# A change to a kernel

A Trainium2 kernel in raw Bass. Each change is traced through the code before it is run; then its result is given, and at the end why.

## The inputs

From the reference program:

~~~python
D_MODEL = 1024
BATCH = 1
SEQ = 512
DEPTH = 2
HEAD_DIM = 64
ROPE_DIM = HEAD_DIM // 4
ROPE_THETA = 500000.0
Q_BLOCK = 128
LN_EPS = 1e-5
DIFF_HEADS = 4
NSA_HEADS = 8
NSA_KV_HEADS = 2
NSA_CMP_LEN = 32
NSA_CMP_STRIDE = 16
NSA_CMP_HIDDEN = 256
NSA_SEL_LEN = 64
NSA_TOPK = 8
NSA_WINDOW = 512
NSA_Q_BLOCK = 64
NSA_N_BRANCH = 3
NSA_BIG = 1e4
NEG = -1e30
FOX_HEADS = D_MODEL // HEAD_DIM
FOX_WIDTH = FOX_HEADS * HEAD_DIM
D_FF = 4 * D_MODEL
ALPHA = (2 * DEPTH) ** 0.25
BETA = (8 * DEPTH) ** -0.25
N_EVEN = (DEPTH + 1) // 2
N_ODD = DEPTH // 2
DIFF_QK = DIFF_HEADS * 2 * HEAD_DIM
DIFF_V = DIFF_HEADS * 2 * HEAD_DIM
NSA_Q = NSA_HEADS * HEAD_DIM
NSA_KV = NSA_KV_HEADS * HEAD_DIM
EVEN_SPLITS = (DIFF_QK, DIFF_QK, DIFF_V, NSA_Q, NSA_KV, NSA_KV, NSA_KV, NSA_KV, NSA_KV, NSA_KV, NSA_HEADS * NSA_N_BRANCH)
EVEN_COLS = sum(EVEN_SPLITS)
EVEN_MIX = DIFF_V + NSA_Q
ODD_SPLITS = (FOX_WIDTH, FOX_WIDTH, FOX_WIDTH, FOX_HEADS)
ODD_COLS = sum(ODD_SPLITS)
DEPTH_2 = 1
def setup_inputs(seed=0):
    out = dict(first_inputs(seed))
    for name, value in second_inputs(seed + 1).items():
        if name != "x":
            out[name + "_2"] = value
    return out
def setup_inputs(seed=0):
    import zlib
    import numpy as np
    out = dict(_drawn_inputs(seed))
    spreads = {}
    factors = {'diff_subln': 23.651,
     'nsa_pe': 30.325,
     'nsa_cmp_b1': 56.516,
     'ctx_2': 8.0,
     'c_ctx_2': 8.0,
     'b_ada_2': 4.245,
     'ssd_conv_b_2': 8.0,
     'ssd_dt_bias_2': 3.251,
     'ssd_d_2': 35.161,
     'ssd_norm_w_2': 4.602,
     'pool_scale_2': 8.0,
     'ln1_b_2': 2.776,
     'ffn_conv_b_2': 8.0,
     'ln2_b_2': 2.852,
     'nsa_cmp_w1': 2.95}
    for name, (base, spread) in spreads.items():
        noise = np.random.default_rng([zlib.crc32(name.encode()), seed]).standard_normal(out[name].shape)
        drawn = base * np.exp(spread * noise) if base else spread * noise
        out[name] = __import__('jax').numpy.asarray(drawn.astype(out[name].dtype))
    for name, factor in factors.items():
        out[name] = (out[name] * factor).astype(out[name].dtype)
    return out
~~~

## The kernel

This version passes the check below. Parts that the changes do not touch are left out, as marked.

~~~python
import math
from contextlib import ExitStack
import numpy as np
import concourse.bass as bass
from concourse import mybir
F32 = mybir.dt.float32
F32R = mybir.dt.float32r
ALU = mybir.AluOpType
ACT = mybir.ActivationFunctionType
AX = mybir.AxisListType
P = 128
D = 1024
S = 512
TT = S // P
KT = D // P
# ... lines 16 to 33 left out
def shape_constants():
    half = 8
# ... lines 36 to 94 left out
        self.total, self.base, self.before, self.own = {}, {}, {}, {}
    def add(self, stage, **counts):
        self.before[stage] = dict(self.total)
        for what, n in counts.items():
            self.base[stage, what] = self.total.get(what, 0)
            self.own[stage, what] = n
            self.total[what] = self.total.get(what, 0) + n
# ... lines 102 to 105 left out
def build(nc, A, out, debug=None):
    where = A["where"]
    st = Stages()
    st.add("proj0", quarters=24, act=24)
# ... lines 110 to 123 stand in the diff
    st.add("out2", quarters=8, dve=8, ln=40, std=8, norm=4)
    st.add("x5", tr=8)
    st.add("ffn2", quarters=88, act=44, hidden=22, dve=8, ln=28, std=4)
# ... lines 127 to 131 left out
    MLPS = ("mlp0", "mlp1")
# ... lines 133 to 150 left out
    for stage, order in LN_ORDER.items():
        assert len(order) == {"out2": 40, "mlp1": 52, "ln_ctx": 12}.get(stage, 28)
    NORMS = ("out0", "mlp0", "out1", "mlp1", "out2", "ffn2")
    UPS, UNITS = 32, 16
    NORMAL = {"mlp0": 8, "mlp1": 10}
    LINEAR = [("U", c) for c in range(6)]
# ... lines 157 to 166 left out
    AT = {x: n for n, x in enumerate(LINEAR)}
# ... lines 168 to 170 left out
    for kind, u in SPLITS[FIRST_SUM:]:
        STAGED += [(kind, u)] if kind != "C" else []
        STAGED += [("C", u - 6)] if kind == "S" and u >= 6 else [("C", u + 8)] if kind == "C" and 2 <= u < 8 else []
    MLP_STAGED, MLP_ENDS = len(STAGED), 4
    C_ROWS = (1, 2, 0, 3)
    HELD_IN = {"mlp0": {8: (0, 1), 9: (4, 3), 10: (8, 5), 11: (None, 4), 12: (None, 5), 13: (None, 6), 14: (12, 7), 15: (None, 7)},
               "mlp1": {10: (4, 3), 11: (8, 5), 12: (None, 6), 13: (None, 7), 14: (None, 8), 15: (None, 9)}}
    LAST_PASS = {"mlp0": (13, 11, 12, 15, 8, 9, 10, 14), "mlp1": (12, 14, 15, 13, 10, 11)}
    ADA_SUM_BEHIND = {6: 0, 9: 1, 12: 2, 15: 3, 19: 4, 22: 5, 25: 6, 28: 7}
    ADA_TURN_BEHIND = {17: 0, 30: 1}
# ... lines 181 to 187 stand in the diff
        step = [c for c, (j, ks) in ADA_STEPS.items() if j == job and k in ks][0]
        ADA_LOAD_BEHIND.setdefault(min(step + 4, UPS - 1), []).append(load)
    FFN = ffn_order()
    UP_AT = {m: n for n, (kind, m) in enumerate(FFN) if kind == "up"}
    DVE_LOWS = FFN.index(("down1", 2))
    DOWN_AT = {(kind, k): n for n, (kind, k) in enumerate(FFN) if kind != "up"}
    SPLIT0, TILE0, at, tiles_at = {}, {}, 0, 0
    for stage, n, n_tiles in (("proj0", 24, 6), ("out0", 8, 6), ("mlp0", MLP_QUARTERS, 0), ("proj1", 28, 6), ("out1", 8, 6), ("mlp1", MLP_QUARTERS, 0), ("w_in", 20, 3), ("out2", 8, 6),
# ... lines 196 to 212 left out
    with ctx:
# ... lines 214 to 217 left out
        def sem(name):
            return ctx.enter_context(nc.semaphore(name))
# ... lines 220 to 231 left out
        XT = sb("XT", [P, KT, S])
        ring = sb("ring", [P, 2, 4096])
# ... lines 234 to 251 left out
        scratch = wide[:, 26:28, :].rearrange("p a b -> p (a b)")
# ... lines 253 to 278 left out
        G = [pb(f"G{i}") for i in range(4)]
        TR = [pb(f"TR{i}") for i in range(2)]
        OB = [pb(f"OB{i}") for i in range(2)]
# ... lines 282 to 291 left out
        x_in = [sem(f"x_tile_{t}_in") for t in range(TT)]
        xt_in = [sem(f"x_features_{n}_in") for n in range(4)]
# ... lines 294 to 297 left out
        quarters = sem("slab_quarters_used")
        act_out = sem("psum_emptied_by_scalar")
        dve_out = sem("psum_emptied_by_vector")
# ... lines 301 to 314 left out
        w_lo = sem("weight_low_parts")
        xt_hi = sem("xt_high_parts")
        up_in = [sem(f"up_weights_{n}_in") for n in range(4)]
        down_in = [sem(f"down_weights_{n}_in") for n in range(3)]
# ... lines 319 to 324 stand in the diff
        raw_sums = sem("down_weight_sums")
        hid_sums = sem("hidden_block_sums")
        staged_h = sem("hidden_block_high_parts")
        staged_l = sem("hidden_block_low_parts")
# ... lines 329 to 417 left out
        def high_split(act, stage, n, first=False):
# ... lines 419 to 421 left out
            elif stage in MLPS:
                act.wait_ge(up_in[n], 16 * ((15 if n < 2 else 1) * MLPS.index(stage) + 1))
# ... lines 424 to 431 left out
            nc.scalar.activation(quarter_part(weights(stage, n)[0], stage, n), quarter_part(raw_quarter(stage, n), stage, n), ACT.Copy).then_inc(w_hi, 1)
        def low_split(eng, tt_, stage, n):
            Q = SPLIT0[stage] + n
            eng.wait_ge(w_hi, Q + 1)
            wh, wl = weights(stage, n)
            tt_(out=quarter_part(wl, stage, n), in0=quarter_part(raw_quarter(stage, n), stage, n), in1=quarter_part(wh, stage, n), op=ALU.subtract).then_inc(w_lo, 1)
        def turn_bank(t, h, stage=None):
# ... lines 439 to 444 left out
        def tile_wait(eng, stage, n0, slab_, t):
            if t < TT - 1:
                eng.wait_ge(tile_done, TILE0[stage] + (TT - 1) * slab_ + t + 1)
            else:
                eng.wait_ge(quarters, st(stage, "quarters") + n0 + 4)
        def n_quarters(stage):
            return len(FFN)
        def hid(c):
            return wide[:, c, :]
# ... lines 454 to 457 left out
        def quarters_in(eng, stage, n):
            eng.wait_ge(quarters, st(stage, "quarters") + n)
# ... lines 460 to 476 left out
        def staged_at(stage, x, u):
            return MLPS.index(stage) * MLP_STAGED + STAGED.index((x, u)) + 1
        def block_high(act, stage, x, u):
# ... lines 480 to 484 left out
            elif x == "B":
                act.wait_ge(hid_sums, 4 * (UNITS * i + u + 1))
                quarters_in(act, stage, AT["U", UPS - 1] + 1 if u < 3 else AT["D", UNITS - 1] + 1 if u == 3 else AT["B", u - 4] + 1)
                src, dst = both(wide, u, 256), pair_of(staged_pair(x, u)[0])
            elif x == "S":
                act.wait_ge(hid_sums, 4 * (UNITS * i + u + 1))
                quarters_in(act, stage, AT["U", UPS - 1] + 1 if u < 4 else AT["S", u - 4] + 1)
                src, dst = unit(u)[:, 0, :], staged_pair(x, u)[0]
            else:
                act.wait_ge(hid_last, UNITS * i + u + 1)
                act.wait_ge(staged_l, staged_at(stage, "S", u))
                src, dst = unit(u)[:, 1:3, :], unit_r(u)[:, 0::3, :]
            nc.scalar.activation(dst, src, ACT.Copy).then_inc(staged_h, 1)
        def block_low(dve, stage, x, u):
            dve.wait_ge(staged_h, staged_at(stage, x, u))
# ... lines 500 to 505 left out
            nc.vector.tensor_tensor(out=lo, in0=src, in1=hi, op=ALU.subtract).then_inc(staged_l, 1)
# ... lines 507 to 510 left out
        def down_count(stage, u):
            i = MLPS.index(stage)
            return 16 * (i + 1 if u == 14 else 8 * i + 8 if u == 15 else (7 if u % 2 else 8) * i + u // 2 + 1)
        def mlp_raw(kind, u):
            if kind == "U":
                r = u if u < 4 else u % 2
                return ring[:, 1, r * 1024:(r + 1) * 1024]
            if kind == "D":
                return raw_down(u)[:, 0:1024]
# ... lines 520 to 526 stand in the diff
            i = MLPS.index(stage)
            if kind == "U":
                eng.wait_ge(up_in[u % 2], 16 * (15 * i + u // 2))
            elif kind == "D":
                eng.wait_ge(down_in[down_slot(u)], down_count(stage, u))
            elif kind == "B":
                eng.wait_ge(first_sums_in[u % 3], 16 * ((6, 5, 5)[u % 3] * i + u // 3 + 1))
            elif kind == "S":
                eng.wait_ge(sixth_sums_in[u % 2], 16 * (8 * i + u // 2 + 1))
            else:
                eng.wait_ge(last_sums_in[u % 8], 32 * (2 * i + u // 8 + 1))
        def mlp_weights(stage, kind, u):
            if kind == "S":
                r = 0 if u == UNITS - 1 else 3
                return [x[:, r, 512 * (u % 2):512 * (u % 2) + 512] for x in (Wh, Wl)]
            if kind == "C" and u >= NORMAL[stage]:
# ... lines 543 to 546 left out
            else:
                r = C_ROWS[u % 4] if kind == "C" else u % 3 if kind == "B" else 3 if (kind, u) == ("D", 15) else AT[kind, u] % 4
# ... lines 549 to 559 left out
        def mlp_high(act, stage, kind, u):
            mlp_landed(act, stage, kind, u)
            quarters_in(act, stage, weights_free(stage, kind, u))
            nc.scalar.activation(mlp_weights(stage, kind, u)[0], mlp_raw(kind, u), ACT.Copy).then_inc(w_hi, 1)
        def mlp_low(dve, stage, kind, u):
            dve.wait_ge(w_hi, SPLIT0[stage] + SPLIT_AT[kind, u] + 1)
            wh, wl = mlp_weights(stage, kind, u)
            nc.vector.tensor_tensor(out=wl, in0=mlp_raw(kind, u), in1=wh, op=ALU.subtract).then_inc(w_lo, 1)
        P1B, P2B = (TR[0], TR[1]), (OB[0], OB[1])
        P7B, P5B, P6B = (G[0], G[1]), (G[2], G[3]), P2B
# ... lines 570 to 624 left out
        def context_bank(n):
            bank, half = ((0, 0), (0, 1), (1, 0), (1, 1), (0, 0), (1, 0), (2, 0))[n]
# ... lines 627 to 717 left out
        def stage_high(act, n):
# ... lines 719 to 722 left out
            for x, src in ((0, QT), (2, KTT)):
                nc.scalar.activation(staged(n)[:, x, :], src[:, n, :], ACT.Copy).then_inc(staged_hi, 1)
        def fox_scalar(act):
# ... lines 726 to 733 left out
            def scale(n):
                act.wait_ge(pair_rec, 4 * n + 4)
                for e in range(2):
                    p = pair_scores(n, e, 3)
                    nc.scalar.activation(p, p, ACT.Copy, scale=rsp[:, n % 2, 3, e:e + 1]).then_inc(pair_scaled_act, 1)
            def mixed_high(n):
# ... lines 740 to 742 left out
                nc.scalar.activation(mixed(n)[0], OB[n % 2][:, :], ACT.Copy).then_inc(mix_hi, 1)
# ... lines 744 to 1172 left out
        def even_gpsimd(gp):
# ... lines 1174 to 1186 left out
            def normed_low(i):
                gp.wait_ge(even_normed_hi, i + 1)
                hi, lo = mixed(i)
                tt(out=lo, in0=wide[:, 8 + i, :], in1=hi, op=ALU.subtract).then_inc(even_normed_lo, 1)
# ... lines 1191 to 1298 left out
        def modulated_low(eng, tt_, stage, t, halves=(0, 1)):
            for h in halves:
                eng.wait_ge(xt_hi, X_HIGH[stage] + high_place(stage, t, h))
                x = [y[:, 4 * h:4 * h + 4, t * P:(t + 1) * P] for y in (XTl, XTh)]
                tt_(out=x[0], in0=modulated(stage, t, h).rearrange("p (b c) -> p b c", b=4), in1=x[1], op=ALU.subtract).then_inc(tr_out, 1)
# ... lines 1304 to 1312 left out
        def gpsimd_second(gp, gain_bias):
            tt = nc.gpsimd.tensor_tensor
            for h in range(2):
                b = slice(4 * h, 4 * h + 4)
                gp.wait_ge(s_twoa, A2.of(f"cth{h}"))
                gp.wait_ge(quarters, st("mlp1", "quarters") + AT["C", 9] + 1)
# ... lines 1319 to 1383 left out
            def low_hidden(p):
                if 0 <= p < 22:
                    gp.wait_ge(hid_hi, h0 + p + 1)
                    y = SUMS[2 * (p % 2)].rearrange("p (a n) -> p a n", a=2)
                    tt(out=hidden_both(HALF[1], p), in0=y, in1=hidden_both(HALF[0], p), op=ALU.subtract).then_inc(hidden, 1)
# ... lines 1389 to 1399 left out
        def tensor_second(pe, stage_start, slab_wait, token_slab, token_slab_by_tile, normalized, first_quarters):
            mm_, tr_ = nc.tensor.matmul, nc.tensor.transpose
            Q0, q0, v = SPLIT0["w_in"], st("w_in", "quarters"), st("mlp1", "dve")
# ... lines 1403 to 1408 left out
            def main_product(n, c=slice(0, S)):
                w = halves_of(n)
# ... lines 1411 to 1422 stand in the diff
            main_product(1, slice(0, 2 * P))
            for n in (2, 3):
# ... lines 1425 to 1528 left out
            def chunk_states(c, x, *free):
                pe.wait_ge(s_two, V2.of(f"xm{c}{x}"))
                for eng, name in free:
                    pe.wait_ge(*((s_two, V2.of(name)) if eng == "V" else (s_twoa, A2.of(name))))
# ... lines 1533 to 1927 left out
        def vector_second(dve, down_wait, layer_norm, first_half):
# ... lines 1929 to 2109 left out
            def gated_residual(x, ps, g, at, alpha=ALPHA_2):
                dve.wait_ge(dve_out, at + (st("out2", "dve") - 1))
                tt(out=ogf, in0=ps, in1=g, op=ALU.mult).then_inc(res_steps, 1)
                dve.wait_ge(res_steps, at)
                stt(out=x, in0=x, scalar=alpha, in1=ogf, op0=ALU.mult, op1=ALU.add).then_inc(dve_out, 1)
# ... lines 2115 to 2120 left out
            def modulated_second(t):
# ... lines 2122 to 2131 left out
                tt(out=lo, in0=y, in1=hi, op=ALU.subtract).then_inc(tr_out, 1)
# ... lines 2133 to 2168 left out
        def _(sp):
            def features(n):
                sp.dma_start(x_raw[:, 2 * n:2 * n + 2, :], A["x_features"][:, 2 * n:2 * n + 2, :]).then_inc(xt_in[n], 16)
            def raw_chunks(first, last, ahead):
                with sp.Fori(0, (last - first) // 2) as i:
                    for s in range(2):
                        sp.wait_ge(w_lo, i * 4 + (2 * first + 2 * s - 2 + ahead))
                        sp.wait_ge(xt_in[0], 16)
                        sp.dma_start(ring[:, 1, s * 2048:(s + 1) * 2048], A["chunks"][bass.ds(i * 2 + (first + s), 1), :, :].rearrange("o p c -> p (o c)")).then_inc(raw_in[s], 16)
            def raw_chunk(c):
                sp.dma_start(ring[:, 1, (c % 2) * 2048:(c % 2 + 1) * 2048], A["chunks"][c]).then_inc(raw_in[c % 2], 16)
            def mlp_loads(stage, start):
                i, Q, q = MLPS.index(stage), SPLIT0[stage], st(stage, "quarters")
                scratch = A["down_sums"][i]
                def up(c):
                    sp.dma_start(mlp_raw("U", c), A["ups"][i, c]).then_inc(up_in[c if c < 4 else c % 2], 16)
# ... lines 2185 to 2193 left out
                def down(u):
                    if u == 0:
                        sp.wait_ge(w_lo, Q + 4)
                    elif u == 1:
                        sp.wait_ge(ln_dve, LN_PLACE[NORMS[NORMS.index(stage) - 1], "bi", TT - 1])
# ... lines 2199 to 2205 left out
                def low_made(x):
                    sp.wait_ge(w_lo, Q + SPLIT_AT[x] + 1)
                def first_sums(u):
                    if u < 2:
                        low_made(("U", UPS - 2 + u))
                    elif u == 2:
                        sp.wait_ge(quarters, q + AT["U", UPS - 1] + 1)
                    else:
                        low_made(("B", u - 3))
                    sp.wait_ge(sums_stored[down_slot(u)], down_count(stage, u))
                    sp.dma_start(mlp_raw("B", u), scratch[u, :, 1024:2048]).then_inc(first_sums_in[u % 3], 16)
                def sixth_sums(u):
# ... lines 2218 to 2230 stand in the diff
                        low_made(("C", u - 8))
                    x = mlp_raw("C", u)
                    sp.dma_start(x[:, 0:512], scratch[u, :, 512:1024]).then_inc(last_sums_in[u % 8], 16)
# ... lines 2234 to 2299 left out
            sp.dma_start(ring[:, 1, :], A["slabs"][1]).then_inc(slab_in[1], 16)
# ... lines 2301 to 2313 left out
            mlp_loads("mlp0", lambda: sp.wait_ge(even_scored, 8 * N_EVEN))
# ... lines 2315 to 2317 left out
            mlp_loads("mlp1", lambda: sp.wait_ge(pair_scored, 8 * N_FOX))
            raw_chunks(RAW0["w_in"] // 2 + 2, RAW0["out2"] // 2, SPLIT0["w_in"] - RAW0["w_in"])
            sp.wait_ge(w_lo, SPLIT0["out2"])
            sp.dma_start(ring[:, 1, 0:2048], A["slabs"][SLAB["dft"][0], :, 0:2048]).then_inc(slab_in[1], 16)
# ... lines 2322 to 2331 left out
        def _(gp):
# ... lines 2333 to 2358 left out
            def block_sums(stage, gain):
                tt, i = nc.gpsimd.tensor_tensor, MLPS.index(stage)
                def weight_sums(u):
                    n, x = 4 * (UNITS * i + u), raw_down(u)
                    b11, b21, b12, b22 = (x[:, c:c + 512] for c in (0, 512, 1024, 1536))
                    gp.wait_ge(down_in[down_slot(u)], down_count(stage, u))
                    tt(out=b22, in0=b22, in1=b12, op=ALU.subtract).then_inc(raw_sums, 1)
                    gp.wait_ge(raw_sums, n + 1)
                    tt(out=b12, in0=b12, in1=b11, op=ALU.subtract).then_inc(raw_sums, 1)
                    gp.wait_ge(w_lo, SPLIT0[stage] + SPLIT_AT["D", u] + 1)
                    gp.wait_ge(raw_sums, n + 2)
                    tt(out=b11, in0=b22, in1=b11, op=ALU.add).then_inc(raw_sums, 1)
                    gp.wait_ge(raw_sums, n + 3)
# ... lines 2372 to 2383 stand in the diff
                    tt(out=a21, in0=a11, in1=a21, op=ALU.add).then_inc(hid_last, 1)
                if stage == "mlp1":
                    gpsimd_inputs(gp)
            block_sums("mlp0", lambda: gain_bias(1, A["ln_gain"][0, 1, :], A["ln_bias"][0, 1, :]))
# ... lines 2388 to 2402 left out
        def _(pe):
            def slab_wait(s, pairs=0):
                pe.wait_ge(slab_in[s % 2], pairs * 16 + 16 * (s // 2 + 1))
            def stage_start(stage):
# ... lines 2407 to 2410 left out
                if v:
                    pe.wait_ge(dve_out, v)
# ... lines 2413 to 2419 stand in the diff
                    elif t == 2 and stage == "x5":
                        pe.wait_ge(tr_out, base + 3 + h)
# ... lines 2422 to 2429 left out
            def normalized(before, stage, t):
                if stage in ("x4", "x5"):
                    pe.wait_ge(ln_norm, st(before, "norm") + t + 1)
# ... lines 2433 to 2436 left out
            def first_quarters(before, tr_stage, stage, first_tile, outs):
# ... lines 2438 to 2441 left out
                for c in (slice(0, 2 * P), slice(2 * P, S)):
                    if c.start:
                        pe.wait_ge(tr_out, st(tr_stage, "tr") + 8)
                    for m, o in enumerate(outs):
                        if c.start == 0:
                            pe.wait_ge(dve_out, st.before[stage]["dve"] + m - 3)
# ... lines 2448 to 2523 left out
                pe.wait_ge(ada_copied, part + 1)
                nc.tensor.transpose(G[3][:, P:2 * P], ADA_SUM[1][:, 0:P], ident).then_inc(ada_turned, 1)
# ... lines 2526 to 2532 stand in the diff
                    for t in range(2):
                        mm = nc.tensor.transpose(TR[(b // 2) % 2][:, (b % 2) * CTX + t * P:(b % 2) * CTX + (t + 1) * P], ctok[:, t, b * P:(b + 1) * P], ident)
                    if b % 2:
                        mm.then_inc(tr_ready, 1)
            def mlp_products(stage, ada, after):
                Q, a, v = SPLIT0[stage], st(stage, "act"), st(stage, "dve")
                def block(bank, t, left, right, first, last):
# ... lines 2540 to 2548 left out
                def ready(kind, x, u):
                    pe.wait_ge(w_lo, Q + SPLIT_AT[kind, u] + 1)
                    pe.wait_ge(staged_l, staged_at(stage, x, u))
# ... lines 2552 to 2582 left out
                def sixth(u):
                    ready("S", "S", u)
                    if u == 0:
                        pe.wait_ge(dve_out, v + 2)
# ... lines 2587 to 2600 left out
                def third(u, ts, last=False):
                    ready("C", "C", u)
                    for t in ts:
                        mm = block(P3B[t], t, last_left(u, 1), rights("C", u, 1), u == 0, last)
                    return mm
                def fourth(u, ts, last=False):
                    ready("C", "C", u)
                    for t in ts:
# ... lines 2609 to 2621 stand in the diff
                for t in range(2):
                    for u in range(normal, UNITS):
                        mm = third(u, (t,), u == UNITS - 1)
                    mm.then_inc(prod_done, 1)
                    after(t)
                for u in range(normal, UNITS):
                    mm = fourth(u, (0,), u == UNITS - 1)
# ... lines 2629 to 2651 left out
            hid = wide[:, 28, :]
# ... lines 2653 to 2660 left out
            def cmp_turn():
                pe.wait_ge(s_smalla, SMALLA["hid"])
# ... lines 2663 to 2706 left out
            pe.wait_ge(tr_out, st("x2", "tr") + 8)
# ... lines 2708 to 2716 left out
        def _(act):
# ... lines 2718 to 2742 left out
            def split_copy(stage, t):
                base = st(stage, "tr")
                for h in range(2):
                    act.wait_ge(tr_ready, base + 2 * t + h + 1)
                    nc.scalar.activation(XTh[:, 4 * h:4 * h + 4, t * P:(t + 1) * P], turn_bank(t, h)[:, :].rearrange("p (b c) -> p b c", b=4),
                                         ACT.Copy).then_inc(xt_hi, 1)
# ... lines 2749 to 2776 left out
            def mlp_scalar(stage):
                q, a = st(stage, "quarters"), st(stage, "act")
                done = 4
                for c in range(UPS):
# ... lines 2781 to 2789 left out
                    act.wait_ge(quarters, q + AT["U", c] + 1)
                    if c == UPS - 1:
                        block_high(act, stage, "B", 0)
                    nc.scalar.activation(hid(c), G[3 if c == 3 else c if c < 3 else (c - 1) % 3][:, :], ACT.Relu).then_inc(act_out, 1)
                    act.wait_ge(act_out, a + c + 1)
                    nc.scalar.activation(hid(c), hid(c), ACT.Square).then_inc(hid_made, 1)
                mlp_high(act, stage, "D", 15)
                block_high(act, stage, "0", 15)
                for kind, u in SPLITS[FIRST_SUM:]:
                    mlp_high(act, stage, kind, u)
                    if kind != "C":
                        block_high(act, stage, kind, u)
                    if kind == "S" and u >= 6:
# ... lines 2803 to 2808 stand in the diff
                            root(0)
                            root(1)
                        elif (kind, u) == ("B", 12):
                            apply(0, ctok)
                            apply(1, ctok)
                        elif (kind, u) == ("C", 9):
                            act.wait_ge(s_two, V2.of("mod3"))
                            modulate_context(0)
                        elif (kind, u) == ("C", 12):
                            modulate_context(1)
            for n in range(4):
                act.wait_ge(xt_in[n], 16)
                for k in (2 * n, 2 * n + 1):
                    nc.scalar.activation(XTh[:, k, :], x_raw[:, k, :], ACT.Copy).then_inc(xt0_hi, 1)
# ... lines 2823 to 2825 left out
            for g in range(24):
# ... lines 2827 to 2849 left out
                nc.scalar.activation(dst_ap, G[g % 4][:, 0:dst_ap.free_size()], ACT.Copy, scale=scale).then_inc(act_out, 1)
# ... lines 2851 to 2856 left out
            def cmp_hidden_out():
                act.wait_ge(quarters, st("cmp", "quarters") + 8)
                nc.scalar.activation(wide[:, 28, :], OB[1][:, :], ACT.Copy).then_inc(s_smalla, 1)
# ... lines 2860 to 2864 left out
            def cmp_tanh():
                act.wait_ge(gelu_steps, 3)
                nc.scalar.activation(scratch[:, 768:1016], scratch[:, 768:1016], ACT.Tanh, scale=math.sqrt(2 / math.pi)).then_inc(s_smalla, 1)
# ... lines 2868 to 2880 left out
            for g in range(24):
# ... lines 2882 to 2894 left out
                nc.scalar.activation(o, G[(g + 1) % 4][:, :], ACT.Copy, scale=sc_).then_inc(act_out, 1)
# ... lines 2896 to 2913 left out
        def _(dve):
# ... lines 2915 to 2925 left out
            def residual(stage, alpha, h, t):
                tile_wait(dve, stage, 4 * h, h, t)
                nc.vector.scalar_tensor_tensor(out=X[:, t, h * 512:(h + 1) * 512], in0=X[:, t, h * 512:(h + 1) * 512], scalar=alpha,
                                               in1=BANKS[1 - h][t][:, :], op0=ALU.mult, op1=ALU.add).then_inc(dve_out, 1)
            def first_half(stage, t, residual_of):
                residual_of(t)
                dve.wait_ge(dve_out, st.total_until(stage, "dve", 7 - t))
# ... lines 2933 to 2964 left out
            def xt_low_tile(stage, done, t):
                for h in range(2):
                    dve.wait_ge(xt_hi, done + 2 * t + h + 1)
                    x = [y[:, 4 * h:4 * h + 4, t * P:(t + 1) * P] for y in (XTl, XTh)]
                    nc.vector.tensor_tensor(out=x[0], in0=turn_bank(t, h)[:, :].rearrange("p (b c) -> p b c", b=4), in1=x[1],
                                            op=ALU.subtract).then_inc(tr_out, 1)
            def between(stage, done, early):
                if early:
                    return {("ga", t): (lambda t=t: xt_low_tile(stage, done, t - 1)) for t in (1, 2)}
                return {("ga", 3): lambda: (xt_low_tile(stage, done, 0), xt_low_tile(stage, done, 1))}
            def down_wait(stage, t):
                if t < TT - 1:
# ... lines 2977 to 2986 stand in the diff
                V2.do("csz", nc.vector.memset(CS2.bitcast(F32), 0.0))
                V2.do("roz", nc.vector.memset(ROWOF.bitcast(F32), 0.0))
                dve.wait_ge(s_two, V2.of("roz"))
                for n in range(4):
                    r = slice(32 * n, 32 * n + 32)
                    V2.do(f"ro{n}", nc.vector.tensor_copy(ROWOF[r, 0, :], ident[r, 32 * n:32 * n + 16]))
                    V2.do(f"rm{n}", nc.vector.tensor_scalar(ROWOF[r, 1, :], ident[r, 32 * n:32 * n + 16], -1.0, None, ALU.mult))
                V2.do("idr", nc.vector.tensor_copy(IDENTR, ident))
                for x, mask in enumerate(("upper", "lower")):
                    V2.do(f"nev{x}", nc.vector.tensor_scalar(NEVER[:, x, :], tab(mask), -1.0, 1.0e30, ALU.add, ALU.mult))
            def hidden_sums(stage, u):
                tt, n = nc.vector.tensor_tensor, 4 * (UNITS * MLPS.index(stage) + u)
                a11, a21 = hid(2 * u)[:, 0:256], hid(2 * u)[:, 256:512]
                a12, a22 = hid(2 * u + 1)[:, 0:256], hid(2 * u + 1)[:, 256:512]
                dve.wait_ge(staged_l, staged_at(stage, "0", u))
                tt(out=a22, in0=a21, in1=a22, op=ALU.add).then_inc(hid_sums, 1)
                dve.wait_ge(hid_sums, n + 1)
                tt(out=a21, in0=a11, in1=a21, op=ALU.subtract).then_inc(hid_sums, 1)
                dve.wait_ge(hid_sums, n + 2)
                tt(out=a11, in0=a22, in1=a11, op=ALU.subtract).then_inc(hid_sums, 1)
                dve.wait_ge(hid_sums, n + 3)
                tt(out=a12, in0=a12, in1=a11, op=ALU.subtract).then_inc(hid_sums, 1)
# ... lines 3009 to 3014 stand in the diff
                        ins = nc.vector.scalar_tensor_tensor(out=x, in0=x, scalar=alpha, in1=bank[:, :], op0=ALU.mult, op1=ALU.add)
                    else:
                        ins = nc.vector.tensor_tensor(out=x, in0=x, in1=bank[:, :], op=sign)
                    ins.then_inc(dve_out, 1)
                def early(t, half, n):
                    dve.wait_ge(dve_out, v + n)
                    nc.vector.bn_stats(stat[:, t, half, :], X[:, t, half * 512:(half + 1) * 512]).then_inc(ln_dve, 1)
                done = 4
                for c in range(UPS):
# ... lines 3024 to 3027 left out
                    while c and done <= min(AT["U", c] + 3, AT["B", 0]):
# ... lines 3029 to 3032 left out
                    elif c % 2 and c >= 5:
                        hidden_sums(stage, (c - 5) // 2)
                    if c in ADA_COPY:
                        ada_copy(ada + ADA_COPY[c])
                    if c in ADA_MOVE:
# ... lines 3038 to 3048 stand in the diff
                        block_low(dve, stage, kind, u)
                    if kind == "S" and u >= 6:
                        block_low(dve, stage, "C", u - 6)
                    if kind == "C" and 2 <= u < 8:
                        block_low(dve, stage, "C", u + 8)
                    if (kind, u) == ("B", 3):
                        quarters_in(dve, stage, AT["D", 15] + 1)
                        for t in range(2):
# ... lines 3057 to 3065 stand in the diff
                    elif (kind, u) == ("B", 8) and stage == "mlp1":
                        dve.wait_ge(s_ctx, 16)
                        layer_norm("ln_ctx", EPS_2, src=ctok, ops=slice(0, 10))
# ... lines 3069 to 3109 stand in the diff
                def own(op, t):
                    dve.wait_ge(ln_dve, LN_PLACE[stage, op, t])
                started = LN_ORDER[stage][:TT] == EARLY
                for op, t in LN_ORDER[stage][TT if started or stage in MLPS else 0:][ops]:
# ... lines 3114 to 3118 left out
                    if op in ("s0", "s1"):
# ... lines 3120 to 3122 left out
                        elif (h or not started) and not mark and residual_of is not None:
# ... lines 3124 to 3127 left out
                            if stage == "out2":
                                dve.wait_ge(dve_out, st("out2", "dve") + MIX_AT[h, t])
                            else:
                                dve.wait_ge(dve_out, st.total_until(stage, "dve", (TT - 1 - t) if started else 2 * (TT - 1 - t) + 1 - h))
# ... lines 3132 to 3170 left out
            for n in range(4):
                for k in (2 * n, 2 * n + 1):
                    dve.wait_ge(xt0_hi, k + 1)
                    nc.vector.tensor_tensor(out=XTl[:, k, :], in0=x_raw[:, k, :], in1=XTh[:, k, :], op=ALU.subtract).then_inc(xt0_lo, 1)
# ... lines 3175 to 3258 left out
            def least_cmp(i):
                r = slice(8 * i, 8 * i + 8)
                step(nc.vector.tensor_reduce(pcm[:, 0, r], pcv[:, r, :], AX.X, ALU.min))
                step(nc.vector.tensor_tensor(out=pcv[:, r, :], in0=pcv[:, r, :], in1=pcm[:, 0, r].unsqueeze(2).to_broadcast([P, 8, N_CMP]), op=ALU.subtract), wait=False)
# ... lines 3263 to 3281 left out
            xt_low_tile("x2", 8, 2)
            xt_low_tile("x2", 8, 3)
# ... lines 3284 to 3328 left out
def kernel(**inputs):
# ... lines 3330 to 3392 left out
    A = {n: nc.dram_tensor(n, v.shape, F32, kind="ExternalInput").ap() for n, v in arrays.items()}
    A["where"] = where
    A["down_sums"] = nc.dram_tensor("down_sums", (2, 16, P, 2048), F32, kind="Internal").ap()
# ... lines 3396 to 3399 left out
~~~

## The check

Each version is built for the chip and then run in the instruction-level simulator with its race detector on. The run must end, and the outputs must be finite and agree with the reference within bounds. A version can fail by a data race, a semaphore race, a deadlock, NaN or inf, wrong values, a read of memory that it has not written, or a refusal by the build. The simulator fills memory that was never written with NaN and refuses most reads of bytes that still belong to an earlier tile.

## Change 1, to the kernel above

~~~diff
--- before.py
+++ after.py
@@ -110,14 +110,14 @@
     st.add("cmp", quarters=8, act=4)
     st.add("out0", quarters=8, dve=8, ln=28, std=4)
     st.add("x1", tr=8)
-    st.add("mlp0", quarters=96, act=32, dve=28, ln=28, std=4)
+    st.add("mlp0", quarters=96, act=32, dve=24, ln=28, std=4)
     st.add("x2", tr=8)
     st.add("proj1", quarters=28, act=25)
     st.add("out1", quarters=8, dve=8, ln=28, std=4)
     st.add("x3", tr=8)
     st.add("ln_ctx", ln=12, std=2, norm=2)
     st.add("x_ctx", tr=4)
-    st.add("mlp1", quarters=96, act=32, dve=28, ln=52, std=8, norm=4)
+    st.add("mlp1", quarters=96, act=32, dve=24, ln=52, std=8, norm=4)
     st.add("x4", tr=8)
     st.add("w_in", quarters=20)
     st.add("dft", quarters=4)
@@ -181,7 +181,7 @@
     ADA_STEPS = {1: (0, (0,)), 2: (0, (1, 2)), 3: (0, (3, 4, 5)), 4: (0, (6, 7)), 5: (1, (0, 1, 2)), 6: (1, (3, 4, 5)), 7: (1, (6, 7))}
     for job, c in ((2, 8), (3, 11), (4, 14), (5, 18), (6, 21), (7, 24)):
         ADA_STEPS.update({c: (job, (0, 1, 2)), c + 1: (job, (3, 4, 5)), c + 2: (job, (6, 7))})
-    ADA_COPY, ADA_MOVE = {17: 0, 30: 1}, {18: 0, 31: 1}
+    ADA_COPY, ADA_MOVE = {16: 0, 29: 1}, {18: 0, 31: 1}
     ADA_LOAD_BEHIND = {}
     for load in range(2, 32):
         job, k = (load - 2) // 4, 2 * ((load - 2) % 4) + 1
@@ -319,6 +319,7 @@
         sums_stored = [sem(f"weight_sums_{n}_stored") for n in range(3)]
         first_sums_in = [sem(f"first_weight_sums_{n}_in") for n in range(3)]
         sixth_sums_in = [sem(f"sixth_weight_sums_{n}_in") for n in range(2)]
+        first_copied = sem("first_product_copied")
         last_sums_in = [sem(f"last_weight_sums_{n}_in") for n in range(8)]
         hid_last = sem("hidden_last_block_sums")
         hid_made = sem("mlp_hidden_squared")
@@ -520,7 +521,7 @@
             if kind == "B":
                 return (ring[:, 1, 0:1024], ring[:, 1, 1024:2048], ring[:, 0, 3072:4096])[u % 3]
             if kind == "S":
-                return XT[:, 6 + u % 2, :]
+                return XT[:, 6 + u % 2, :] if u < 15 else ring[:, 1, 1024:1536]
             a, r = C_RAW[u % 8]
             return ring[:, a, r * 1024:(r + 1) * 1024]
         def mlp_landed(eng, stage, kind, u):
@@ -1411,12 +1412,12 @@
                 return split_products(main_bank(n)[0:16 if n == 0 else P, c],
                                       [(w[0][:, k, :], w[1][:, k, :], XTh[:, k, c], XTl[:, k, c]) for k in range(KT)])
             pe.wait_ge(s_twog, G2.of("ctl1"))
-            pe.wait_ge(dve_out, v + 26)
+            pe.wait_ge(dve_out, v + 22)
             for n in range(3):
                 context_product(n)
             normalized("mlp1", "x4", 2)
             context_product(3)
-            pe.wait_ge(dve_out, v + 28)
+            pe.wait_ge(dve_out, v + 24)
             pe.wait_ge(tr_out, st("x4", "tr") + 4)
             main_product(0, slice(0, 2 * P))
             normalized("mlp1", "x4", 3)
@@ -2218,13 +2219,13 @@
                     if u < 2:
                         sp.wait_ge(quarters, q + AT["U", UPS - 1] + 1)
                     else:
-                        low_made(("S", u - 2))
+                        low_made(("S", u - 2) if u < 15 else ("B", 13))
                     sp.dma_start(mlp_raw("S", u), scratch[u, :, 0:512]).then_inc(sixth_sums_in[u % 2], 16)
                 def last_sums(u):
                     if u < 2:
                         sp.wait_ge(sums_stored[0], down_count(stage, 15))
                     elif u < 5:
-                        low_made(("B", (15, 13, 14)[u - 2]))
+                        low_made((("B", 15), ("S", 15), ("B", 14))[u - 2])
                     elif u < 8:
                         sp.wait_ge(quarters, q + AT[(("B", 13), ("B", 15), ("S", 15))[u - 5]] + 1)
                     else:
@@ -2372,12 +2373,27 @@
                     tt(out=b21, in0=b11, in1=b21, op=ALU.subtract).then_inc(raw_sums, 1)
                     gp.wait_ge(raw_sums, n + 4)
                     gp.dma_start(A["down_sums"][i, u], x).then_inc(sums_stored[down_slot(u)], 16)
+                def hidden_sums(u):
+                    n = 4 * (UNITS * i + u)
+                    a11, a21 = hid(2 * u)[:, 0:256], hid(2 * u)[:, 256:512]
+                    a12, a22 = hid(2 * u + 1)[:, 0:256], hid(2 * u + 1)[:, 256:512]
+                    gp.wait_ge(staged_l, staged_at(stage, "0", u))
+                    gp.wait_ge(hid_sums, n)
+                    tt(out=a22, in0=a21, in1=a22, op=ALU.add).then_inc(hid_sums, 1)
+                    gp.wait_ge(hid_sums, n + 1)
+                    tt(out=a21, in0=a11, in1=a21, op=ALU.subtract).then_inc(hid_sums, 1)
+                    gp.wait_ge(hid_sums, n + 2)
+                    tt(out=a11, in0=a22, in1=a11, op=ALU.subtract).then_inc(hid_sums, 1)
+                    gp.wait_ge(hid_sums, n + 3)
+                    tt(out=a12, in0=a12, in1=a11, op=ALU.subtract).then_inc(hid_sums, 1)
                 for u in range(UNITS):
                     weight_sums(u)
                 if stage == "mlp1":
                     gp.wait_ge(sums_stored[2], down_count(stage, 14))
                     gp.dma_start(ctok, A["ctx_2"].rearrange("o (t p) d -> p (o t) d", p=P)).then_inc(s_ctx, 16)
                 gain()
+                for u in (14, 15):
+                    hidden_sums(u)
                 for u in range(UNITS):
                     gp.wait_ge(staged_l, staged_at(stage, "B", u))
                     a11, a21 = hid(2 * u)[:, 0:256], hid(2 * u)[:, 256:512]
@@ -2413,7 +2429,7 @@
             def turn(stage, src, t):
                 base = st(stage, "tr")
                 if t == 1 and stage in ("x2", "x4"):
-                    pe.wait_ge(dve_out, st("mlp0" if stage == "x2" else "mlp1", "dve") + 24)
+                    pe.wait_ge(dve_out, st("mlp0" if stage == "x2" else "mlp1", "dve") + 16)
                 for h in range(2):
                     if t >= 2 and stage == "x4":
                         pe.wait_ge(xt_hi, X_HIGH["x4"] + high_place("x4", t - 2, h))
@@ -2526,7 +2542,7 @@
             def turn_context(r):
                 if r == 0:
                     pe.wait_ge(ln_norm, st("ln_ctx", "norm") + 2)
-                    pe.wait_ge(dve_out, st("mlp1", "dve") + 10)
+                    pe.wait_ge(dve_out, st("mlp1", "dve") + 8)
                 else:
                     pe.wait_ge(tr_out, st("x_ctx", "tr") + 2)
                 for b in range(4 * r, 4 * r + 4):
@@ -2609,13 +2625,13 @@
                         mm = block(P4B[t], t, last_left(u, 0), rights("C", u, 0), u == 0, last)
                     return mm
                 normal = NORMAL[stage]
-                pe.wait_ge(dve_out, v + 14)
+                pe.wait_ge(dve_out, v + 8)
                 third(0, (0, 1))
                 for u in range(normal):
                     if u + 1 < normal:
                         third(u + 1, (0, 1))
                     if u == 0:
-                        pe.wait_ge(dve_out, v + 18)
+                        pe.wait_ge(dve_out, v + 12)
                     fourth(u, (0, 1)).then_inc(quarters, 1)
                     if stage == "mlp1" and u in (3, 6):
                         turn_context(u // 3 - 1)
@@ -2803,6 +2819,10 @@
                         block_high(act, stage, "C", u - 6)
                     if kind == "C" and 2 <= u < 8:
                         block_high(act, stage, "C", u + 8)
+                    if (kind, u) == ("S", 13):
+                        quarters_in(act, stage, AT["B", 13] + 1)
+                        for t in range(2):
+                            nc.scalar.activation(XT[:, t, :], P1B[t][:, :], ACT.Copy).then_inc(first_copied, 1)
                     if stage == "mlp1":
                         root, apply = context_norm()
                         if (kind, u) == ("B", 9):
@@ -2977,10 +2997,11 @@
                     dve.wait_ge(tile_done, TILE0[stage] + t + 1)
                 else:
                     dve.wait_ge(quarters, st(stage, "quarters") + n_quarters(stage))
-            def scale_columns():
+            def modulation_columns():
                 dve.wait_ge(ada_moved, 8)
                 for n, c in enumerate((8, 32, 56)):
                     V2.do(f"mod{n + 1}", nc.vector.tensor_scalar(modc[:, c:c + 8], modc[:, c:c + 8], 1.0, None, ALU.add))
+            def constant_columns():
                 V2.do("halfw", nc.vector.tensor_scalar(cols2[:, 84:116], cols2[:, 84:116], 0.5, None, ALU.mult))
                 V2.do("bdz", nc.vector.memset(bd[:, :, :], 0.0))
                 V2.do("pwz", nc.vector.memset(poolw[:, :, :], 0.0))
@@ -3009,6 +3030,7 @@
             def mlp(stage, alpha, ada, hooks={}):
                 q, v = st(stage, "quarters"), st(stage, "dve")
                 ends = MLPS.index(stage) * MLP_ENDS
+                A_SUM, B_SUM = (XT[:, a:a + 2, :] for a in (0, 2))
                 def evacuate(t, half, bank, first=False, sign=ALU.add):
                     x = X[:, t, half * 512:(half + 1) * 512]
                     if first:
@@ -3038,11 +3060,9 @@
                         ada_move(ada + ADA_MOVE[c])
                     if c in ADA_STEPS:
                         ada_steps_of(ada + ADA_STEPS[c][0] // 4, ADA_STEPS[c][0] % 4, ADA_STEPS[c][1])
-                hidden_sums(stage, 14)
                 block_low(dve, stage, "B", 0)
                 mlp_low(dve, stage, "D", 15)
                 block_low(dve, stage, "0", 15)
-                hidden_sums(stage, 15)
                 for kind, u in SPLITS[FIRST_SUM:]:
                     mlp_low(dve, stage, kind, u)
                     if kind != "C":
@@ -3057,9 +3077,6 @@
                             evacuate(t, 0, P2B[t], first=True)
                     elif kind == "S" and u < 2:
                         evacuate(u, 1, P1B[u], first=True)
-                    elif kind == "B" and 4 <= u < 6:
-                        for half in range(2):
-                            evacuate(u - 2, half, P1B[u - 4], first=True)
                     elif kind == "S" and 2 <= u < 4:
                         dve.wait_ge(dve_out, v + u - 1)
                         evacuate(u - 2, 0, P1B[u - 2])
@@ -3069,41 +3086,54 @@
                     elif (kind, u) == ("B", 11) and stage == "mlp1":
                         layer_norm("ln_ctx", EPS_2, src=ctok, ops=slice(10, 12))
                     elif kind == "B" and 12 <= u < 14:
-                        early(u - 12, 0, u - 3)
+                        early(u - 12, 0, u - 7)
                     elif (kind, u) == ("S", 15):
                         dve.wait_ge(prod_done, ends + 1)
+                        dve.wait_ge(first_copied, 2 * MLPS.index(stage) + 2)
+                        for t in range(2):
+                            nc.vector.tensor_tensor(out=A_SUM[:, t, :], in0=A_SUM[:, t, :], in1=P7B[t][:, :], op=ALU.add).then_inc(dve_out, 1)
+                        quarters_in(dve, stage, AT["B", 15] + 1)
+                        dve.wait_ge(dve_out, v + 4)
+                        for t in range(2):
+                            evacuate(t, 1, P5B[t])
+                        for t in range(2):
+                            evacuate(2 + t, 1, P5B[t], first=True)
+                    elif (kind, u) == ("C", 4):
+                        quarters_in(dve, stage, AT["S", 15] + 1)
                         dve.wait_ge(dve_out, v + 8)
                         for t in range(2):
-                            for half in range(2):
-                                evacuate(2 + t, half, P7B[t])
-                        quarters_in(dve, stage, AT["B", 15] + 1)
+                            nc.vector.tensor_tensor(out=B_SUM[:, t, :], in0=A_SUM[:, t, :], in1=P6B[t][:, :], op=ALU.add).then_inc(dve_out, 1)
+                    elif (kind, u) == ("C", 5):
+                        dve.wait_ge(dve_out, v + 10)
+                        for t in range(2):
+                            evacuate(t, 1, P6B[t])
+                    elif (kind, u) == ("C", 6):
                         dve.wait_ge(dve_out, v + 14)
                         for t in range(2):
-                            evacuate(t, 1, P5B[t])
-                            evacuate(2 + t, 1, P5B[t])
-                    elif kind == "C" and 4 <= u < 7:
-                        dve.wait_ge(dve_out, v + 18)
-                        quarters_in(dve, stage, AT["S", 15] + 1)
+                            evacuate(2 + t, 0, B_SUM[:, t, :], first=True)
+                    elif (kind, u) == ("C", 7):
                         for t in range(2):
-                            evacuate(*((2 + t, 1), (2 + t, 0), (t, 1))[u - 4], P6B[t])
-                    elif (kind, u) == ("C", 7):
+                            evacuate(2 + t, 1, B_SUM[:, t, :])
+                    elif (kind, u) == ("C", 8):
                         early(2, 1, 19)
                         early(3, 1, 20)
-                    if (kind, u) == ("C", 8) and stage == "mlp1":
-                        scale_columns()
+                    if stage == "mlp1" and (kind, u) == ("C", 8):
+                        modulation_columns()
+                if stage == "mlp1":
+                    constant_columns()
                 def last_tile(t, half):
                     if t < 2:
                         dve.wait_ge(prod_done, ends + 2 + t)
-                        dve.wait_ge(dve_out, v + 23 + t)
+                        dve.wait_ge(dve_out, v + 15 + t)
                         evacuate(t, 1, P3B[t])
                     else:
                         if t == 2:
                             dve.wait_ge(prod_done, ends + 4)
                         else:
                             quarters_in(dve, stage, MLP_QUARTERS)
-                        dve.wait_ge(dve_out, v + 19 + t)
+                        dve.wait_ge(dve_out, v + 15 + t)
                         evacuate(t, 0, P4B[t - 2], sign=ALU.subtract)
-                    dve.wait_ge(dve_out, v + 25 + t)
+                    dve.wait_ge(dve_out, v + 21 + t)
                 layer_norm(stage, LN_EPS, residual_of=last_tile, eps_then=EPS_2, hooks=hooks)
             norms = [0]
             def layer_norm(stage, eps, src=X, residual_of=None, eps_then=None, hooks={}, ops=slice(0, None)):
~~~

### Trace

1. Hunks in order.
- `dve` count of mlp0 and mlp1: 28 to 24.
- `ADA_COPY`: 17 to 16 and 30 to 29.
- New semaphore `first_copied`.
- `mlp_raw("S", 15)`: from `XT[:, 7, :]` to `ring[:, 1, 1024:1536]`.
- w_in waits on `dve_out`: v+26/28 to v+22/24.
- SP: S15's load waits for B13's low part; C3's load waits for S15's low part.
- GpSimd takes over hidden sums 14 and 15.
- PE: `turn` 24 to 16, `turn_context` 10 to 8, `third` 14 to 8, `fourth` 18 to 12.
- ACT copies P1B (TR0, TR1) into `XT[:, 0:2, :]` at S13.
- `scale_columns` is split in two.
- DVE combines through `A_SUM` = XT rows 0-1 and `B_SUM` = XT rows 2-3, with renumbered waits.

2. Count of `dve_out` from v. B3 gives 1,2 (P2 into X[t,0]); S0,S1 give 3,4 (P1 into X[t,1]); S2,S3 give 5,6. S15 gives 7,8 (A_SUM += P7), 9,10 (P5 into X[t,1]) and 11,12 (P5 first into X[2+t,1]). C4 gives 13,14; C5 15,16; C6 17,18; C7 19,20; the last tiles 21 to 24. The total is 24, as declared.

3. Waits inside DVE. `early(u - 12, 0, u - 7)` asks 5 and 6, the S2 and S3 writes. Before P5 the wait is v+4, which covers X[t,1]. C4 waits v+8 for A_SUM; C5 v+10; C6 v+14 for B_SUM. C7 adds to X[2+t,1], written at 11,12, and the v+14 wait already passed covers it. `early(2,1,19)` and `early(3,1,20)` match C7. `last_tile` asks 15,16 for t=0,1 and 17,18 for t=2,3, then 21 to 24: each names its own producer.

4. Arithmetic. Before, X[2+t,0] received P1+P7+P6-P4 and X[2+t,1] P1+P7+P5+P6. Now B_SUM = P1+P7+P6; X[2+t,0] takes it with `first=True` and loses P4, and X[2+t,1] takes P5 first and then B_SUM. Alpha enters once for each half. The values agree up to rounding.

5. PSUM release. `third` at v+8 follows the last P7B read; `fourth` at v+12 follows the last P5B read. `turn_context` writes TR after v+8, and the A_SUM adds at 7,8 follow `dve.wait_ge(first_copied, 2 * MLPS.index(stage) + 2)`, so ACT's reads of TR have ended. `turn` at v+16 follows C5, the last read of P6B (OB). The w_in waits 22 and 24 name P3B and P4B reads, as 26 and 28 did. No bank is released early.

6. ACT's P1 copy: could it collide with DVE's reads of TR at S2,S3? S13's staging waits for the product of S9 (`AT["S", u - 4] + 1`), whose low part DVE made after S3 in its strict FIFO. That orders them. The copy is fp32 PSUM to SBUF, legal on ScalarE. Other holders of XT rows 0-3 depend on `raw_down`, which is left out; if slot 1 lies there, B13's load waited on `sums_stored` for u=13, and the copy waits for B13's product.

7. Hidden sums on GpSimd. DVE's last call is at c=31, u=13, raising `hid_sums` to 4*(16i+14). GpSimd waits `hid_sums >= 4*(16i+14)` for u=14, steps one at a time, and then takes u=15 from 4*(16i+15). Thus increments from two engines never overlap. It waits for `staged_l` of ("0", 15), which DVE makes right after the U loop without needing sums 14 or 15. B14 and S14 wait on the count. No cycle follows in the printed lines.

8. `ADA_COPY` at 16 follows the sum behind U15, and at 29 the sum behind U28; DVE has made the low parts up to AT[U,c]+3 when it reaches the copy, subject to the left-out body of that loop. `mod3` stays at C8, before ACT's wait at C9; the constants only move later in DVE order.

9. S15's bytes. B13 used ring[1,1024:2048] (13 % 3 = 1). S15 loads after B13's low part, when both readers of that raw slot are finished. C3, the old successor by its old wait on B13, now waits for S15's low part. The bytes are guarded.

10. S15's semaphore. The load still does `.then_inc(sixth_sums_in[u % 2], 16)`, so S13 and S15 both count on `sixth_sums_in[1]`. `mlp_landed` waits 16*(8i+7) for S13 and 16*(8i+8) for S15: 112 and 128 in mlp0. Before, S15's issue waited `low_made(("S", 13))`, so S13 had landed and its wait was over. The change removes that. Does B13's low part imply it?

11. ACT at S13 does `quarters_in(act, stage, AT["B", 13] + 1)`, so B13's split has to precede S13's in ACT's order or ACT would block itself. DVE follows the same `SPLITS` list. B13's low part is therefore made before S13's, and it does not depend on S13's load landing.

12. Does SP's order close it? With S loads issued in index order, S14 waits for S12's low part and so bounds only S12's load; S13 was issued after S11's low part. Nothing printed between S13's and S15's issue waits for S13's data. The calls' order on SP is left out; an intervening `last_sums(2)` waiting on B15 could order it if B15 follows S13 in `SPLITS`, but no printed line shows that.

13. The effect: with `sixth_sums_in[1]` at 96, both DMAs may add their engine increments together. The Trainium skill's page on DMA says two DMAs in flight on one semaphore let a wait pass before the earlier transfer has fully landed, and that completion is not FIFO per issuing engine. Wait 112 can be met partly by S15's increments, while ACT and DVE read XT[:, 7, :] half filled. The same holds in mlp1 at 240.

14. Ranking. Counts, banks, arithmetic and the hand-over to GpSimd hold. The open fault is the shared `sixth_sums_in[1]`: S15's load lost its order behind S13's wait when its raw slot moved. The forecast is a semaphore race in mlp0, with stale reads of S13's sums as its possible consequence. The left-out SP order keeps a pass possible.

Verdict before the run: it fails with a semaphore race (chance of passing: 33 in 100).

### Result

The version failed with a semaphore race.

~~~text
SemaphoreRace: SP (I-435) increments semaphore 150:sixth_weight_sums_1_in from 112 to 128 and is not ordered after Activation (I-13715)'s wait for it >= 112, which can be met by SP (I-425) (incremented it to 112) and also by this update: on hardware the wait may pass after either.
~~~

## Trying a fix

Steps 10 to 13 found it: I-425 is S13's load reaching 112 and I-435 S15's reaching 128, while I-13715 is ACT's wait in `mlp_landed` for S13. The repair can order S15's load after that wait; S13's low part does so and also follows B13's.

~~~diff
--- before.py
+++ after.py
@@ -2220,5 +2220,5 @@
                         sp.wait_ge(quarters, q + AT["U", UPS - 1] + 1)
                     else:
-                        low_made(("S", u - 2) if u < 15 else ("B", 13))
+                        low_made(("S", u - 2))
                     sp.dma_start(mlp_raw("S", u), scratch[u, :, 0:512]).then_inc(sixth_sums_in[u % 2], 16)
                 def last_sums(u):
~~~

S13's low part waits for ACT's high part, made after the wait for 112, so S15's increments follow that wait in both MLP stages. B13 precedes S13 in the split order, so the new raw slot stays guarded. The kernel before the change had this same wait, which makes a new deadlock unlikely. The left-out layout of `raw_down`, the reuse of XT rows and the GpSimd hand-over could still hide a second fault. Chance of passing: 77 in 100.

The patched version passed the check.

The run confirms that `low_made(("S", u - 2))` for every u >= 2 closes the race; the patched version was not run on a chip. The patch cures the fault by taking back one line, and S15's load gives up its wait for B13's low part. A semaphore of S15's own, with its waits recounted, is another place to mend. The new raw slot and the GpSimd hand-over passed, but no run tested either alone.

## Why change 1 failed

Increments of two DMAs in flight on one semaphore can mix, so a wait can pass before the transfer it names has landed; the Trainium skill's DMA page states this. An increment that a wait did not count is safe when it is ordered after that wait, or after the increments that the wait counted; here S15's was ordered after neither. Before the change, `low_made(("S", 13))` gave that order: the low part follows ACT's high part, which follows the wait. A chip could read stale bytes of S13; not run.

The trace in hindsight. The forecast of a semaphore race in mlp0 was right. Steps 10 to 13 decided it. The result settles step 12's doubt for mlp0: the unseen SP call order does not put S15's load behind S13's wait.

Step 13's claim for mlp1 recounts to 16*(8+7) = 240 and stands by the code; the message shows mlp0 alone. Steps 6 and 8 rested on left-out lines (`raw_down`, the loop's body), and step 12 on the left-out SP order. The patched version keeps the other hunks and passed, so the check raised nothing there.

To carry over. When a load gets a new buffer and its issue wait changes with it, check whether the old wait also kept it behind the wait for the previous load on the same DMA semaphore, or behind that load's completion. If nothing else gives one of these two orders, both loads can be in flight on one count.
